# A change to a kernel

A Trainium2 kernel in raw Bass. Each change is traced through the code before it is run; then its result is given, and at the end why.

## The inputs

From the reference program:

~~~python
D_MODEL = 1024
BATCH = 1
SEQ = 128
DEPTH = 2
DEC_BATCH = 1
DEC_SEQ = 256
PAST_LEN = 128
GRID_W = 64
N_BRANCH = 4
BRANCH_W = D_MODEL // 4
POOL_GROUPS = 4
POOL_GC = BRANCH_W // POOL_GROUPS
POOL_WINDOWS = (2, 4, 8, 16)
DA_HEADS = 4
DA_HD = BRANCH_W // DA_HEADS
DA_D = DA_HD // 2
FT_GROUPS = 4
FT_GC = BRANCH_W // FT_GROUPS
MLA_HEADS = 4
MLA_NOPE = 64
MLA_ROPE = 32
MLA_V = 64
MLA_QK = MLA_NOPE + MLA_ROPE
Q_LORA = 192
KV_LORA = 128
FFN_HIDDEN = 2816
CONV_W = 3
ROPE_BASE = 10000.0
EPS = 1e-6
Q_BLOCK = 128
GATE_COLS = N_BRANCH * D_MODEL
POOL_COLS = BRANCH_W
DA_COLS = 3 * DA_HEADS * DA_HD
FT_COLS = BRANCH_W
MLA_COLS = Q_LORA + KV_LORA + MLA_ROPE
IN_COLS = GATE_COLS + POOL_COLS + DA_COLS + FT_COLS + MLA_COLS
IN_SPLITS = [GATE_COLS, GATE_COLS + POOL_COLS, GATE_COLS + POOL_COLS + DA_COLS,
             GATE_COLS + POOL_COLS + DA_COLS + FT_COLS]
kernel_name = 'hybrid_diffusion_prefix_trunk_step'
~~~

The reference program's inputs, by name, type and shape:

~~~text
x_prompt: float32 [1, 128, 1024]
x_sample: float32 [1, 256, 1024]
c: float32 [1, 1024]
c_ctx: float32 [1024]
cache_diff_k: float32 [1, 2, 128, 4, 64]
cache_diff_v: float32 [1, 2, 128, 4, 64]
cache_mla_ckv: float32 [1, 2, 128, 128]
cache_mla_krope: float32 [1, 2, 128, 32]
w_ada: float32 [2, 1024, 6144]
b_ada: float32 [2, 6144]
g_norm1: float32 [2, 1024]
g_norm2: float32 [2, 1024]
w_in: float32 [2, 1024, 5728]
pool_w: float32 [2, 4, 64, 64]
pool_scale: float32 [2, 256]
diff_qnorm: float32 [2, 32]
diff_knorm: float32 [2, 32]
diff_lambda: float32 [2, 4, 32]
diff_subln: float32 [2, 64]
mla_qa_norm: float32 [2, 192]
w_uq: float32 [2, 192, 384]
mla_kv_norm: float32 [2, 128]
w_ukv: float32 [2, 128, 512]
mla_qnorm: float32 [2, 96]
mla_knorm: float32 [2, 96]
w_branch: float32 [2, 4, 256, 1024]
w_out: float32 [2, 1024, 1024]
w_up: float32 [2, 1024, 5632]
conv_w: float32 [2, 3, 5632]
conv_b: float32 [2, 5632]
w_down: float32 [2, 2816, 1024]
~~~

## The kernel

This version passes the check below. Parts that the changes do not touch are left out, as marked.

~~~python
import math
from contextlib import ExitStack
import concourse.bass as bass
from concourse import mybir
F32 = mybir.dt.float32
F32R = mybir.dt.float32r
ACT = mybir.ActivationFunctionType
ALU = mybir.AluOpType
AX = mybir.AxisListType.X
P = 128
D = 1024
KD = D // P
DEPTH = 2
CTX, LAT, PAST = 128, 256, 128
L0 = CTX
TOK = CTX + LAT
GRID_W = 64
HEADS = 4
HD = 64
DAD = 32
QKW = 96
NOPE, ROPE, VW = 64, 32, 64
QL, KVL = 192, 128
FFN = 2816
FB = FFN // P
EPS = 1e-6
WINDOWS = (2, 4, 8, 16)
UNIT = KD * P
SLOTS = 4
U_MIX, U_GATE, U_BR, U_OUT, U_UP, U_DN = 13, 32, 8, 8, 2 * FB, 3 * KD
# ... lines 31 to 35 left out
UNITS = D0 + U_DN
SKIP = 7
ADA = 48
HEAD = 16
START_ADA = 6
WARM = 11
CHUNK = (1, 0, 2, 3, 4, 5)
ADA_ORDER = ([(0, q, k) for q in range(6) for k in range(KD)]
# ... lines 44 to 47 left out
ADA_AT = {unit: c for c, unit in enumerate(ADA_ORDER)}
ATTN_ADA = (HEAD + KD, 72)
MIX_ADA = (7, 9, 10, 11)
NORM_ADA = (40, 88)
UP_ADA, DOWN_ADA, HOLE_ADA = 48, 56, 64
RING = [*range(16, 40), *range(48, 64), *range(72, 88)]
ADA_STEP = ([0] * 12 + [2, 2, 2, 2, 0, 0, 2, 0, 2, 0, 2, 2],) * 2
ADA_TAIL = (0, 0)
MOD_STEP = {17: 3}
STRIP = 32
PREP_GATES = 8
SCORE_BANK = (2, 3, 6, 7)
UQ_BANK, UK_BANK = (3, 2, 6, 7), (2, 6, 7, 4)
FOURIER_BANK, POOL_BANK = (5, 2, 6), (3, 7)
STEPS = 24
MIX = ["xa0", "xa1", "q0", "q1", "k0", "k1", "xc0", "xc1", "v0", "v1", "cq", "ckv", "cqr"]
PJ = {n: i for i, n in enumerate(("xa0", "xa1", "xc0", "xc1", "q0", "q1", "k0", "k1", "cq", "ckv", "cqr"))}
SPLIT_ORDER = (0, 1, 4, 5, 2, 3, 6, 7)
SQUARES = 5
BRANCH = [(d, n) for d in range(2) for n in range(3)] + [(0, 3), (1, 3)] + [(d, n) for d in range(2, KD) for n in range(4)]
BRANCH_BANK = [(0, 1, 3, 6, 2, 4, 5)[use % 7] for use in range(len(BRANCH))]
OUT_BANK = (2, 5, 4, 0)
SUM_BANK = (4, 3)
GATED = 4
MERGED_AT = [BRANCH.index((d, 3)) + 1 for d in range(KD)]
HEAD_PARAMS = 8 + 8 + ADA
# ... lines 74 to 81 left out
PW = _n
SQUARED = ("q0", "q1", "k0", "k1", "cq", "ckv", "cqr")
CCOL = {n: (i * P, (i + 1) * P) for i, n in enumerate(("ones", "ident", "ones32", "ones64"))}
CCOL["dft"] = (4 * P, 6 * P)
CCOL["cos"] = (6 * P, 8 * P)
CCOL["sin"] = (8 * P, 10 * P)
CCOL["spread"] = (10 * P, 11 * P)
CW = 11 * P
ROTATE = [j ^ 8 for j in range(32)]
TP_C, TP_L = 0, 4 * CTX
TF_C = TP_L + 4 * 2 * LAT
TF_L = TF_C + 2 * CTX
TW = TF_L + 2 * 2 * LAT
HC = 2 * PAST + HEADS * HD + PAST + PAST
def mod_bank(layer, q):
    return (6, 0) if (layer, q) == (1, 2) else (7, 2 * P * (q % 2))
def score_bank(i, m):
    return SCORE_BANK[2 * (i % 2) + m] if i < 12 else SCORE_BANK[0]
def half(h):
    return slice(h % 2 * NOPE, h % 2 * NOPE + NOPE)
class Links:
    def __init__(self, eng, sem):
        self.eng, self.sem, self.n = eng, sem, 0
    def __call__(self, ins):
        self.n += 1
        return ins.then_inc(self.sem, 1)
    def wait(self, but=0):
        self.eng.wait_ge(self.sem, self.n - but)
def program(nc, stream, start_w, ada_w, start_ada, params, caches, consts, time_consts, x_in, cond,
            y_out, k_out, v_out, ckv_out, krope_out):
    ctx = ExitStack()
    with ctx:
        def tile(name, width, offset, dt=F32, parts=P):
            offset = -(-offset // 32) * 32
            return nc.alloc_sbuf_tensor_at(name, [parts, width], dt, offset=offset), offset + 4 * width
        def sem(name):
            return ctx.enter_context(nc.semaphore(name))
        def blocks(t, width=TOK):
            return t[:, :].rearrange("p (k t) -> p k t", t=width)
# ... lines 121 to 142 left out
        sc2_t, o = tile("scale2", 2 * KD, o)
        cond_t, o = tile("cond", 2 * KD, o)
        conds_t, o = tile("cond_silu", STRIP * KD, o)
        condx_t, o = tile("cond_raw", 2 * KD, o)
        sm, o = tile("small", 24, o)
        top = o
        gate_a, o = tile("gates_a", PREP_GATES * TOK, top)
        tail = o
        tc, o = tile("time_consts", TW, tail)
        rs_at = -(-o // 32) * 32
        rs_t, o = tile("rstd", 4 * (TOK + PAST), o)
        z_t, o = tile("pool_z", 3 * 2 * P, o)
        fa_t, o = tile("fourier_a", 3 * 4 * P, o)
        prep_end = o
        gate_b, o = tile("gates_b", (U_GATE - PREP_GATES) * TOK, tail)
        o = max(o, prep_end)
        first_at = o
        br_t, o = tile("branch", 8 * TOK, o)
        val_at = o
# ... lines 162 to 206 left out
        mhi, mlo, br, pj = blocks(mhi_t), blocks(mlo_t), blocks(br_t), blocks(pj_t)
# ... lines 208 to 218 left out
        branch_bank = [BRANCH_BANK[BRANCH.index((d, n))] for d in range(KD) for n in range(4)]
        ftmp = ft_t[:, :].rearrange("p (a n t) -> p a n t", a=2, n=4)
        gates = [blocks(gate_a)[:, g] if g < PREP_GATES else blocks(gate_b)[:, g - PREP_GATES]
                 for g in range(U_GATE)]
        rs = blocks(rs_t, TOK + PAST)
        exps = wide_t[:, 4 * TOK:4 * TOK + 4 * 384].rearrange("p (a m k) -> p a m k", a=2, m=2)
        pts = (pt_t[:, :], pj_t[:, PJ["cq"] * TOK:PJ["cq"] * TOK + 3 * P])
        pt = [t.rearrange("p (k q) -> p k q", q=P) for t in pts]
        rsn = rs_t[:, 0:TOK]
        zz, fa = blocks(z_t, 2 * P), blocks(fa_t, 4 * P)
        wb = [(whi[s][:, :].rearrange("p (k m) -> p k m", m=P), wlo[s][:, :].rearrange("p (k m) -> p k m", m=P))
              for s in range(SLOTS)]
        wv = [(whi[s][:, :].rearrange("p (k m) -> p k m", m=2 * P), wlo[s][:, :].rearrange("p (k m) -> p k m", m=2 * P))
              for s in range(SLOTS)]
        small = sm[:, :]
        EPSC, NEGLAM, GSUB = small[:, 0:1], small[:, 1:2], small[:, 2:3]
        def pc(name, a=0, b=None, p0=0, p1=P):
            lo, hi = PCOL[name]
            return par[p0:p1, lo + a:(hi if b is None else lo + b)]
        def cc(name, p0=0, p1=P, a=0, b=None):
            lo, hi = CCOL[name]
            return cn[p0:p1, lo + a:(hi if b is None else lo + b)]
        def strip(g):
            return slice(32 * g, 32 * g + 32)
        def head_sums():
            return cn[:, CCOL["ones32"][0]:CCOL["ones32"][1]:4]
        def head_spread(g):
            return cn[strip(g), CCOL["spread"][0]:CCOL["spread"][1]]
        def row_spread(g):
            return cn[strip(g), CCOL["ident"][0] + 32 * g:CCOL["ident"][0] + 32 * g + 1].to_broadcast([32, QKW])
        bank = [ctx.enter_context(nc.psum_tensor(f"bank{i}", [P, 512], F32)) for i in range(8)]
        RANGES = ((0, CTX, 0), (L0, TOK, 1))
        TILES = (0, L0, L0 + P)
# ... lines 252 to 273 left out
        lam_prod, lam_exp = sem("lam_prod_ready"), sem("lam_exp")
        psq, pss, prs = sem("prep_sq"), sem("prep_ss"), sem("prep_rstd")
        da_normed, ckv_normed, da_roped = sem("da_normed"), sem("ckv_normed"), sem("da_roped")
        uq_done, uq_out, uqsq, uqss, uqrs, uq_normed = (
            sem(n) for n in ("uq_done", "uq_out", "uq_sq", "uq_ss", "uq_rstd", "uq_normed"))
        da_spread, uq_spread, uk_spread = sem("da_spread"), sem("uq_spread"), sem("uk_spread")
        uk_done, uk_out, kr_copied, uksq, ukss, ukrs, uk_normed = (
            sem(n) for n in ("uk_done", "uk_out", "kr_copied", "uk_sq", "uk_ss", "uk_rstd", "uk_normed"))
        vm_done, vm_out, mla_roped = sem("vm_done"), sem("vm_out"), sem("mla_roped")
        tm1_done, tm1_out, tm2_done, tm2_out = sem("tm1_done"), sem("tm1_out"), sem("tm2_done"), sem("tm2_out")
        scores_done, nm_ready, exp_done, probs_ready, turned, turned_out, av_done, av_out = (
            sem(n) for n in ("scores_done", "negmax_ready", "exp_done", "probs_ready", "turned", "turned_out",
                             "av_done", "av_out"))
        subsq, subss, subrs, sub_out = sem("sub_sq"), sem("sub_ss"), sem("sub_rstd"), sem("sub_out")
        br_hi, br_lo = sem("branch_hi"), sem("branch_lo")
        br_done, gated_ready, merged_ready, mrg_hi, mrg_lo = (
            sem(n) for n in ("branch_done", "gated_ready", "merged_ready", "merged_hi", "merged_lo"))
        x1_ready, x2_ready = sem("x1_ready"), sem("x2_ready")
        tap1, conv_g, conv_v, mlp_tanh, mlp_full, mlp_hi, mlp_lo = (
            sem(n) for n in ("tap1", "conv_gate", "conv_val", "mlp_tanh", "mlp_full", "mlp_hi", "mlp_lo"))
        FROM = 1
        block = ctx.enter_context(nc.Block())
        @block.sync
        def _(sp):
            def load_ada(n):
                c = RING[n]
                sp.wait_ge(ada_done, max(RING[n - 2] + 1, HEAD) if n >= 2 else HEAD)
                sp.dma_start(ada[n % 2][:, :], ada_w[c - HEAD:c - HEAD + 1, :, :].rearrange("a p n -> (a p) n")).then_inc(ada_loaded[n % 2], 16)
            def load_norm_ada(l, n):
                c = NORM_ADA[l] + n
                sp.dma_start(norm_ada[n][:, :], ada_w[c - HEAD:c - HEAD + 1, :, :].rearrange("a p n -> (a p) n")
                             ).then_inc(norm_ada_loaded[n // 4], 16)
            def load_hole_ada(n):
                c = HOLE_ADA + n
                sp.dma_start(heada[:, n], ada_w[c - HEAD:c - HEAD + 1, :, :].rearrange("a p n -> (a p) n")
                             ).then_inc(hole_ada_loaded[n // 4], 16)
# ... lines 310 to 324 left out
            for l in range(DEPTH):
                def load_unit(u, i=0):
                    n = l * UNITS + i * SLOTS + u - SKIP
                    if n >= SLOTS:
                        sp.wait_ge(unit_done, FROM + SKIP + n - SLOTS + 1)
                    sp.dma_start(raw[n % SLOTS][:, :],
                                 stream[n:n + 1, :, :].rearrange("a p n -> (a p) n")
                                 ).then_inc(raw_loaded[n % SLOTS], 16)
                def load_params(c0, c1, done):
                    sp.dma_start(par[:, c0:c1], params[l:l + 1, :, c0:c1].rearrange("a p n -> (a p) n")).then_inc(done, 16)
# ... lines 335 to 345 left out
                if l == 0:
                    sp.wait_ge(unit_done, FROM + SKIP)
                sp.dma_start(tc[:, :], time_consts).then_inc(tc_loaded, 16)
                first_step = G0 + PREP_GATES
# ... lines 350 to 405 left out
        def _(pool):
            nc.gpsimd.memset(small[:, 0:1], EPS).then_inc(eps_ready, 1)
            own = Links(pool, pool_own)
            for l in range(DEPTH):
                def sum_squares(n):
                    at = (l * 2 + n - 1) * SQUARES
                    pool.wait_ge(sq_ready, at + 2)
                    own(nc.gpsimd.tensor_tensor(wide[:, 0:2, :], wide[:, 0:2, :], wide[:, 2:4, :], ALU.add))
                    pool.wait_ge(sq_ready, at + 3)
                    own(nc.gpsimd.tensor_tensor(wide[:, 4, :], wide[:, 4, :], wide[:, 5, :], ALU.add))
                    own.wait(1)
                    own(nc.gpsimd.tensor_tensor(wide[:, 0, :], wide[:, 0, :], wide[:, 1, :], ALU.add))
                    own.wait()
                    nc.gpsimd.tensor_tensor(wide[:, 0, :], wide[:, 0, :], wide[:, 4, :], ALU.add).then_inc(sq_summed, 1)
                if l > 0:
                    sum_squares(0)
                pool.wait_ge(da_normed, l * 4 + 4)
                pool.wait_ge(mix_out, (l + 1) * U_MIX)
                pool.dma_start(k_out[l:l + 1, :, :].rearrange("a p n -> (a p) n").rearrange("p (b t) -> p b t", t=CTX),
                               pj[:, PJ["k0"]:PJ["k1"] + 1, 0:CTX]).then_inc(stored, 16)
                pool.dma_start(v_out[l:l + 1, :, :].rearrange("a p n -> (a p) n"), val[:, 0, :]).then_inc(stored, 16)
                pool.dma_start(krope_out[l:l + 1, :, :].rearrange("a p n -> (a p) n"),
                               pj[NOPE:QKW, PJ["cqr"], 0:CTX]).then_inc(stored, 16)
                pool.wait_ge(ckv_normed, l + 1)
                pool.dma_start(ckv_out[l:l + 1, :, :].rearrange("a p n -> (a p) n"),
                               pj[:, PJ["ckv"], 0:CTX]).then_inc(stored, 16)
                pool.wait_ge(stored, l * 64 + 64)
                for d in range(KD):
                    g = gated[d % GATED]
                    pool.wait_ge(gated_ready, FROM + l * KD * 4 + MERGED_AT[d])
                    if d >= 4:
                        pool.wait_ge(mrg_lo, l * KD + d - 3)
                    own(nc.gpsimd.tensor_tensor(g[:, 0:2, :], g[:, 0:2, :], g[:, 2:4, :], ALU.add))
                    own.wait()
                    nc.gpsimd.tensor_tensor(msum[:, d % 4, :], g[:, 0, :], g[:, 1, :], ALU.add).then_inc(merged_ready, 1)
                sum_squares(1)
        @block.scalar
        def _(act):
            def A(out, in_, func, **kw):
                return nc.scalar.activation(out, in_, func, **kw)
            def logs():
                nc.scalar.preload_act_table_set("natural_log_exp_and_others")
            def tanhs():
                nc.scalar.preload_act_table_set("exp_and_others")
# ... lines 450 to 453 left out
            def square(k, n=2):
                A(wide[:, k:k + n, :], x[:, k:k + n, :], ACT.Square).then_inc(sq_ready, 1)
# ... lines 456 to 459 left out
            for l in range(DEPTH):
                def split(u, i=0):
                    n = l * UNITS + i * SLOTS + u - SKIP
                    s = n % SLOTS
                    act.wait_ge(raw_loaded[s], 16 * (n // SLOTS + 1))
                    if n >= SLOTS:
                        act.wait_ge(unit_done, FROM + SKIP + n - SLOTS + 1)
                    A(whi[s][:, :], raw[s][:, :], ACT.Copy).then_inc(hi_ready, 1)
                def rstds(items, after={}):
                    for i in range(len(items) + 1):
                        if i < len(items):
                            out, ss, width, ready, (semaphore, count) = items[i]
                            act.wait_ge(semaphore, count)
                            own(A(out, ss, ACT.Ln, scale=1.0 / width, bias=EPSC[0:out.shape[0]]))
                        if i >= 1:
                            out, ready = items[i - 1][0], items[i - 1][3]
                            own.wait(1 if i < len(items) else 0)
                            A(out, out, ACT.Exp, scale=-0.5).then_inc(ready, 1)
                        if i in after:
                            after[i]()
# ... lines 480 to 495 left out
                def start_high(j):
                    act.wait_ge(start_w_loaded[j], 16)
                    A(start_hi[j][:, :], start_raw[j][:, :], ACT.Copy).then_inc(start_w_hi, 1)
                norm(0)
                if l == 0:
                    for u in range(SKIP, SKIP + 3):
                        split(u)
                for u in range(U_MIX):
# ... lines 504 to 512 left out
                    if name in PJ:
                        rows = QKW if name == "cqr" else P
                        b = u if u < (3 if l else SKIP) else u % 2
                        A(pj[0:rows, PJ[name], :], bank[b][0:rows, 0:TOK], ACT.Copy).then_inc(mix_out, 1)
                    elif name == "v0":
                        A(val[:, 0:2, :], bank[u % 2][:, :].rearrange("p (t c) -> p t c", t=2), ACT.Copy).then_inc(mix_out, 1)
                    else:
                        A(val[:, 2, :], bank[u % 2][:, 0:2 * P], ACT.Copy).then_inc(mix_out, 1)
                    if name in SQUARED:
                        i, rows = SQUARED.index(name), NOPE if name == "cqr" else P
                        act.wait_ge(mix_out, l * U_MIX + u + 1)
                        A(wide[0:rows, i, :], pj[0:rows, PJ[name], :], ACT.Square).then_inc(psq, 1)
                def gate(g):
                    u = G0 + g
                    act.wait_ge(unit_done, FROM + l * UNITS + u + 1)
                    if g < PREP_GATES:
                        A(gates[g], bank[u % 2][:, 0:TOK], ACT.Copy).then_inc(gate_ready, 1)
                    else:
                        A(gates[g], bank[u % 2][:, 0:TOK], ACT.Tanh, scale=0.5).then_inc(gate_ready, 1)
# ... lines 532 to 536 left out
                for h in range(HEADS):
# ... lines 538 to 540 left out
                    act.wait_ge(uq_done, l * HEADS + h + 1)
                    A(qm[0:QKW, h, :], bank[4 + h][0:QKW, 0:TOK], ACT.Copy).then_inc(uq_out, 1)
                act.wait_ge(uq_out, (l + 1) * HEADS)
                A(wide[0:QKW, 0:4, :], qm[0:QKW, :, :], ACT.Square).then_inc(uqsq, 1)
                act.wait_ge(tm1_done, l * 5 + 1)
                A(zz[:, 0:2, :], bank[2][:, :].rearrange("p (t c) -> p t c", t=2), ACT.Copy).then_inc(tm1_out, 1)
                act.wait_ge(tm1_done, l * 5 + 2)
                A(zz[:, 2, :], bank[3][:, 0:2 * P], ACT.Copy).then_inc(tm1_out, 1)
                gate(2)
                split(G0 + 5)
                rstds([(rs_t[:, TOK:2 * TOK], bank[4][:, 0:TOK], QKW, uqrs, (uqss, l + 1))])
                act.wait_ge(vm_done, l * 2 + 1)
                A(vm[:, 0:2, :], bank[3][:, :].rearrange("p (t c) -> p t c", t=2), ACT.Copy).then_inc(vm_out, 1)
                act.wait_ge(uk_out, l * 5 + 1)
                act.wait_ge(kr_copied, (l + 1) * 2)
# ... lines 556 to 564 left out
                act.wait_ge(vm_done, l * 2 + 2)
                A(vm[:, 2:4, :], bank[3][:, :].rearrange("p (t c) -> p t c", t=2), ACT.Copy).then_inc(vm_out, 1)
                gate(5)
                split(G0 + 8)
                gate(6)
                split(G0 + 9)
                for t in range(3):
                    act.wait_ge(tm1_done, l * 5 + 3 + t)
                    A(fa[:, t, :], bank[FOURIER_BANK[t]][:, :], ACT.Copy).then_inc(tm1_out, 1)
                for b in range(2):
                    act.wait_ge(tm2_done, l * 4 + b + 1)
                    A(br[:, b, :], bank[POOL_BANK[b]][:, 0:TOK], ACT.Copy, scale=pc("pool_scale", b, b + 1)).then_inc(tm2_out, 1)
                gate(7)
                for b in range(2):
                    act.wait_ge(tm2_done, l * 4 + b + 3)
                    A(br[:, 4 + b, :], bank[4 + b][:, 0:TOK], ACT.Copy).then_inc(tm2_out, 1)
                tanhs()
                def turn_out(i):
                    act.wait_ge(turned, l * STEPS + i + 1)
                    act.wait_ge(av_done, FROM + l * STEPS // 2 + i // 2)
                    n = P if (i // 4) % 3 == 0 else 3 * P
                    A(pts[i % 2][:, 0:n], bank[4][:, 0:n], ACT.Copy).then_inc(turned_out, 1)
                def split_branch(n):
                    b = SPLIT_ORDER[n]
                    A(branch_hi[b], br[:, b, :], ACT.Copy).then_inc(br_hi, 1)
                for i in range(STEPS):
                    if i >= 2:
# ... lines 592 to 595 left out
                    c = 8 + 8 * (i % 2)
                    for m in range(maps):
                        ins = A(exps[:, i % 2, m, 0:n], bank[score_bank(i, m)][:, 0:n], ACT.Exp,
                                scale=DAD ** -0.5 if i < 12 else QKW ** -0.5,
                                bias=small[:, c + 2 + m:c + 3 + m], accum_out=small[:, c + 4 + m:c + 5 + m])
                    ins.then_inc(exp_done, 1)
                    split(G0 + PREP_GATES + i + 2)
                    if 2 <= i < 6:
                        if i == 2:
                            act.wait_ge(tm2_out, (l + 1) * 4)
                        split_branch(i - 2)
                    if i in (19, 20):
                        act.wait_ge(sub_out, (l + 1) * 2)
                        split_branch(i - 15)
                    if i < PREP_GATES:
                        act.wait_ge(gate_ready, l * U_GATE + i + 1)
                        A(gates[i], gates[i], ACT.Tanh, scale=0.5)
                    if i == 16:
                        logs()
# ... lines 615 to 618 left out
                    if i == 14:
                        act.wait_ge(av_out, FROM + l * 6 + 3)
                        A(wide[:, 0:2, :], br[:, 2:4, :], ACT.Square).then_inc(subsq, 1)
                turn_out(STEPS - 2)
                split(B0 + 2)
# ... lines 624 to 629 left out
                for d in range(KD + 1):
# ... lines 631 to 634 left out
                    if d >= 1:
                        act.wait_ge(merged_ready, l * KD + d)
                        A(mhi[:, d - 1, :], msum[:, (d - 1) % 4, :], ACT.Copy, scale=0.5).then_inc(mrg_hi, 1)
                for d in range(KD - 1):
                    if d in (2, 4, 6):
# ... lines 640 to 650 left out
                for i in range(FB // 2):
                    for j in range(2):
# ... lines 653 to 667 left out
                        A(ghi[:, i * 2 + j, :], f[:, 3, :],
                          ACT.Copy).then_inc(mlp_hi, 1)
                for u in range(3, U_DN + 1):
                    if u < U_DN:
# ... lines 672 to 684 left out
        def _(dve):
            V = nc.vector
            setup = sem("setup")
            V.memset(conds_t[:, :], 0.0).then_inc(setup, 1)
            dve.wait_ge(cond_exp, 1)
            V.tensor_scalar(condx, condx, 1.0, None, ALU.add).then_inc(setup, 1)
            dve.wait_ge(setup, 2)
            V.reciprocal(condx, condx).then_inc(setup, 1)
# ... lines 693 to 700 left out
            for h in range(2):
# ... lines 702 to 706 left out
                V.tensor_tensor(wide[:, 4 * h:4 * h + 2, :], wide[:, 4 * h:4 * h + 2, :], wide[:, 4 * h + 2:4 * h + 4, :],
                                ALU.add).then_inc(start_sq_sum, 1)
            own = Links(dve, dve_own)
            for l in range(DEPTH):
                def split(u, i=0):
                    n = l * UNITS + i * SLOTS + u - SKIP
                    s = n % SLOTS
                    dve.wait_ge(hi_ready, n + 1)
                    V.tensor_tensor(wlo[s][:, :], raw[s][:, :], whi[s][:, :].bitcast(F32), ALU.subtract).then_inc(lo_ready, 1)
                def low(out, full, high):
                    return V.tensor_tensor(out, full, high.bitcast(F32), ALU.subtract)
# ... lines 718 to 733 left out
                def scales(out, k0, gain):
                    own.wait()
                    own(V.scalar_tensor_tensor(out, mod[:, k0:k0 + KD, :], 1.0,
                                               pc(gain).unsqueeze(2).to_broadcast([P, KD, 2]), ALU.add, ALU.mult))
# ... lines 738 to 755 left out
                def start_low(j):
                    dve.wait_ge(start_w_hi, j + 1)
                    V.tensor_tensor(start_lo[j][:, :], start_raw[j][:, :], start_hi[j][:, :].bitcast(F32), ALU.subtract
                                    ).then_inc(start_w_lo, 1)
# ... lines 760 to 797 left out
                def lambdas():
                    lam = pc("lam").rearrange("p (a b d) -> p a b d", a=2, b=2)
                    lp = lamp_t[:, :].rearrange("p (a d) -> p a d", a=2)
                    dve.wait_ge(par_loaded, 32 * l + 32)
                    own(V.tensor_tensor(lp, lam[:, :, 0, :], lam[:, :, 1, :], ALU.mult))
                    own.wait()
                    V.reduce_sum(small[:, 4:6], lp, AX).then_inc(lam_prod, 1)
                    dve.wait_ge(lam_exp, l + 1)
                    own(V.tensor_tensor(small[:, 1:2], small[:, 7:8], small[:, 6:7], ALU.subtract))
                    own.wait()
                    own(V.tensor_tensor(NEGLAM, NEGLAM, pc("lam_init"), ALU.subtract))
                    own(V.tensor_tensor(GSUB, pc("subln"), pc("one_minus_init"), ALU.mult))
                for u in range(1 if l else SKIP + 1, U_MIX):
# ... lines 811 to 818 left out
                    if u == U_MIX - 1:
# ... lines 820 to 822 left out
                        for i, (n0, n1) in enumerate((("q0", "q1"), ("k0", "k1"))):
# ... lines 824 to 831 left out
                            own.wait()
                            V.tensor_tensor(xs, xs, tmp, ALU.add).then_inc(da_roped, 1)
                dve.wait_ge(prs, l * 3 + 2)
                r = pj[:, PJ["ckv"], :]
# ... lines 836 to 891 left out
                def attention_out(i):
                    n, c0 = (2 if i < 12 else 6), TILES[(i // 4) % 3]
                    dve.wait_ge(av_done, FROM + (l * STEPS + i + 1) // 2)
                    V.tensor_copy(br[:, n:n + 2, c0:c0 + P],
                                  bank[5][:, 0:2 * P].rearrange("p (b t) -> p b t", b=2)).then_inc(av_out, 1)
                def low_branch(n):
                    b = SPLIT_ORDER[n]
                    dve.wait_ge(br_hi, l * 8 + n + 1)
                    low(brl[:, b, :], br[:, b, :], branch_hi[b]).then_inc(br_lo, 1)
                def maxima(i):
                    maps = 2 if i < 12 else 1
                    n = P if (i // 4) % 3 == 0 else 3 * P
                    c = 8 + 8 * (i % 2)
                    dve.wait_ge(scores_done, l * STEPS + i + 1)
                    for m in range(maps):
                        own(V.reduce_max(small[:, c + m:c + m + 1], bank[score_bank(i, m)][:, 0:n], AX))
                    own.wait()
                    V.tensor_scalar(small[:, c + 2:c + 2 + maps], small[:, c:c + maps],
                                    -(DAD if i < 12 else QKW) ** -0.5, None, ALU.mult).then_inc(nm_ready, 1)
# ... lines 911 to 949 left out
                def merged_low(d):
                    dve.wait_ge(mrg_hi, l * KD + d + 1)
                    V.scalar_tensor_tensor(mlo[:, d, :], msum[:, d % 4, :], 0.5, mhi[:, d, :].bitcast(F32),
                                           ALU.mult, ALU.subtract).then_inc(mrg_lo, 1)
# ... lines 954 to 976 left out
                def residual(d, b, gate0, done):
                    for a, e, c in RANGES:
                        ins = V.scalar_tensor_tensor(x[:, d, a:e], bank[b][:, a:e], mod[:, gate0 + d, c:c + 1], x[:, d, a:e],
                                                     ALU.mult, ALU.add)
                    ins.then_inc(done, 1)
# ... lines 982 to 1037 left out
        def _(pe):
            T = nc.tensor
            def modulate(w, c):
                at, q, k = ADA_ORDER[c]
                b, c0 = mod_bank(at, q)
                n = 2 * P
                for strip in range(4):
                    p0 = STRIP * strip
                    ins = T.matmul(bank[b][p0:p0 + STRIP, c0:c0 + n], conds[:, k, :], w[:, strip * n:(strip + 1) * n],
                                   start=k == 0, stop=k == KD - 1)
                ins.then_inc(ada_done, 1)
            def ring_ada(c0, c1):
                for c in range(c0, c1):
                    at, q, k = ADA_ORDER[c]
                    n = RING.index(c)
                    if k == 0 and (at, q) != (1, 2):
                        pe.wait_ge(mod_read, FROM + 6 * at + q)
                    pe.wait_ge(ada_loaded[n % 2], 16 * (n // 2 + 1))
                    modulate(ada[n % 2], c)
            def norm_units(l):
                pe.wait_ge(mod_read, FROM + 6 * l + 5)
                for n in range(KD):
                    if n % 4 == 0:
                        pe.wait_ge(norm_ada_loaded[n // 4], 64 * (l + 1))
                    modulate(norm_ada[n], NORM_ADA[l] + n)
            def hole_units():
                for n in range(KD):
                    if n % 4 == 0:
                        pe.wait_ge(hole_ada_loaded[n // 4], 64)
                    modulate(heada[:, n], HOLE_ADA + n)
            pe.wait_ge(ones_loaded, 16)
            for l in range(DEPTH):
                def unit_ready(u, i=0):
                    n = l * UNITS + i * SLOTS + u - SKIP
                    pe.wait_ge(hi_ready, n + 1)
                    pe.wait_ge(lo_ready, n + 1)
                def dense(out, u, ws, hi, lo, first=True, last=True):
                    s = (l * UNITS + u - SKIP) % SLOTS
                    n = len(ws)
                    for k, w in enumerate(ws):
                        T.matmul(out, wb[s][0][:, w, :], hi[k], start=first and k == 0, stop=False)
                        T.matmul(out, wb[s][0][:, w, :], lo[k], start=False, stop=False)
                        ins = T.matmul(out, wb[s][1][:, w, :], hi[k], start=False, stop=last and k == n - 1)
                    return ins
                HI = [ahi[:, k, :] for k in range(KD)]
                LO = [alo[:, k, :] for k in range(KD)]
# ... lines 1084 to 1100 left out
                def square_sums(n):
                    out, at = bank[SUM_BANK[n]][:, 0:TOK], (l * 2 + n - 1) * SQUARES
                    pe.wait_ge(sq_summed, l * 2 + n)
                    T.matmul(out, cc("ones"), wide[:, 0, :], start=True, stop=False)
                    pe.wait_ge(sq_ready, at + SQUARES - 1)
                    T.matmul(out, cc("ones"), wide[:, KD - 2, :], start=False, stop=False)
                    pe.wait_ge(sq_ready, at + SQUARES)
                    T.matmul(out, cc("ones"), wide[:, KD - 1, :], start=False, stop=True).then_inc(ss_done, 1)
                def start_squares():
                    for _ in range(WARM):
                        T.matmul(bank[6][:, 0:P], cc("ones"), cc("ones"), start=True, stop=True)
                    for h in range(2):
                        pe.wait_ge(start_sq_sum, h + 1)
                        for k in (4 * h, 4 * h + 1):
                            ins = T.matmul(bank[4][:, 0:TOK], cc("ones"), wide[:, k, :], start=k == 0, stop=k == 5)
                    ins.then_inc(ss_done, 1)
                def start_modulate(j):
                    w = start_ada_buf[j % START_ADA]
                    pe.wait_ge(start_ada_loaded[j % START_ADA], 16 * (j // START_ADA + 1))
                    if j >= 1:
                        pe.wait_ge(start_read, j)
                    n = 2 * STRIP
                    for k in range(KD):
                        for strip in range(4):
                            p0, c = STRIP * strip, (k * 4 + strip) * n
                            ins = T.matmul(bank[7][p0:p0 + STRIP, j * n:(j + 1) * n], conds[:, k, :], w[:, c:c + n],
                                           start=k == 0, stop=k == KD - 1)
                    ins.then_inc(ada_done, 2)
                def start_products(j):
                    pe.wait_ge(start_w_lo, j + 1)
                    pe.wait_ge(norm_lo, j + 1)
                    for u in range(SKIP):
                        out = bank[u][:, 0:TOK]
                        wh, wl = start_hi[j][:, u * P:(u + 1) * P], start_lo[j][:, u * P:(u + 1) * P]
                        T.matmul(out, wh, HI[j], start=j == 0, stop=False)
                        T.matmul(out, wh, LO[j], start=False, stop=False)
                        ins = T.matmul(out, wl, HI[j], start=False, stop=j == KD - 1)
                        if j == KD - 1:
                            ins.then_inc(unit_done, 1)
# ... lines 1140 to 1168 left out
                for u in range(3 if l else SKIP, U_MIX):
                    if MIX[u] == "v0":
                        values(u)
                    elif MIX[u] in PJ:
# ... lines 1173 to 1178 left out
                        if u == U_MIX - 2:
                            pe.wait_ge(prs, l * 3 + 1)
                            for i in range(4):
                                T.matmul(bank[2 + i][:, 0:TOK], head_spread(i), rs_t[strip(i), 0:TOK],
                                         start=True, stop=True).then_inc(da_spread, 1)
                        unit_ready(u)
                        pe.wait_ge(mix_out, l * U_MIX + u - 1 if l or u > SKIP else 2)
                        dense(bank[u % 2][:, 0:TOK], u, range(KD), HI, LO).then_inc(unit_done, 1)
                    if l == 0 and MIX[u] != "v1" and u + (MIX[u] == "v0") in MIX_ADA:
                        c = HEAD + 2 * MIX_ADA.index(u + (MIX[u] == "v0"))
                        ring_ada(c, c + 2)
                def gate(g):
                    u = G0 + g
                    unit_ready(u)
                    if g < 2:
                        pe.wait_ge(mix_out, (l + 1) * U_MIX - 1 + g)
                    else:
                        pe.wait_ge(gate_ready, l * U_GATE + g - 1)
                    dense(bank[u % 2][:, 0:TOK], u, range(KD), HI, LO).then_inc(unit_done, 1)
                gate(0)
                pe.wait_ge(mod_read, FROM + 6 * l + 3)
                pe.wait_ge(psq, l * 7 + 7)
                T.matmul(bank[7][:, 0:TOK], cc("ones"), wide[:, 5, :], start=True, stop=True).then_inc(pss, 1)
                T.matmul(bank[6][:, 0:TOK], cc("ones"), wide[:, 4, :], start=True, stop=False)
                T.matmul(bank[6][:, 0:TOK], cc("ones", 0, NOPE), wide[0:NOPE, 6, :], start=False, stop=True).then_inc(pss, 1)
                gate(1)
                pe.wait_ge(prs, (l + 1) * 3)
# ... lines 1206 to 1209 left out
                for h in range(HEADS):
                    T.matmul(bank[4 + h][0:QKW, 0:TOK], pc("w_uq_b", h * QKW, (h + 1) * QKW, 0, NOPE), pj[0:NOPE, PJ["cqr"], :],
                             start=False, stop=True).then_inc(uq_done, 1)
                for t, c0 in enumerate(TILES):
                    for b in range(2):
# ... lines 1215 to 1221 left out
                def latent_values(t):
                    src = ca[:, 512:512 + PAST] if t == 3 else pj[:, PJ["ckv"], TILES[t]:TILES[t] + P]
                    return T.matmul(bank[3][:, (t % 2) * 256:(t % 2) * 256 + 256].rearrange("p (h c) -> p h c", h=HEADS),
                                    src, wk[:, :, NOPE:], start=True, stop=True)
# ... lines 1226 to 1238 left out
                for h in range(HEADS):
                    T.matmul(bank[4 + h // 2][half(h), 0:TOK], wk[:, h, 0:NOPE], pj[:, PJ["ckv"], :],
                             start=True, stop=True).then_inc(uk_done, 1)
                pe.wait_ge(vm_out, l * 2 + 1)
                pe.wait_ge(uk_out, l * 5 + 1)
                for h in range(HEADS):
                    T.matmul(bank[UQ_BANK[h]][0:QKW, 0:TOK], row_spread(h), rs_t[strip(h), TOK:2 * TOK],
                             start=True, stop=True).then_inc(uq_spread, 1)
                gate(4)
                pe.wait_ge(uksq, (l + 1) * 2)
# ... lines 1249 to 1252 left out
                T.matmul(bank[5][0:QKW, :], cc("ones", 0, QKW, 0, QKW), wide_t[0:QKW, 4 * TOK:4 * TOK + 512],
                         start=True, stop=True).then_inc(ukss, 1)
                pe.wait_ge(uq_normed, l * HEADS + 1)
                latent_values(2)
# ... lines 1257 to 1260 left out
                for h in range(HEADS):
                    T.matmul(bank[UK_BANK[h]][0:QKW, 0:TOK], row_spread(h), rs_t[strip(h), 2 * TOK:3 * TOK],
                             start=True, stop=True).then_inc(uk_spread, 1)
                gate(6)
                pe.wait_ge(ukrs, (l + 1) * 2)
# ... lines 1266 to 1283 left out
                            c = TP_L + (g * 2 + t) * LAT
                            ins = T.matmul(bank[POOL_BANK[b]][r:r + HD, L0:TOK], zz[:, 1 + t, g * HD:(g + 1) * HD],
                                           tc[:, c:c + LAT], start=t == 0, stop=t == 1)
                    ins.then_inc(tm2_done, 1)
                gate(7)
                pe.wait_ge(tm1_out, (l + 1) * 5)
                pe.wait_ge(uk_normed, l * 5 + 4)
                for b in range(2):
                    for q in range(2):
                        T.matmul(bank[4 + b][:, 0:CTX], fa[:, 0, (2 * b + q) * P:(2 * b + q + 1) * P],
                                 tc[:, TF_C + q * CTX:TF_C + (q + 1) * CTX], start=q == 0, stop=q == 1)
                    for t in range(2):
                        for q in range(2):
                            c = TF_L + (q * 2 + t) * LAT
                            ins = T.matmul(bank[4 + b][:, L0:TOK], fa[:, 1 + t, (2 * b + q) * P:(2 * b + q + 1) * P],
                                           tc[:, c:c + LAT], start=t == 0 and q == 0, stop=t == 1 and q == 1)
                    ins.then_inc(tm2_done, 1)
                pe.wait_ge(tm2_out, l * 4 + 2)
                pe.wait_ge(da_roped, FROM + (l + 1) * 2)
                def pair_scores(i):
                    qt, b = (i // 4) % 3, i % 4 // 2
                    q0 = TILES[qt]
                    if i >= 1:
                        pe.wait_ge(exp_done, l * STEPS + i)
                    rows = [slice(r * DAD, (r + 1) * DAD) for r in range(4)]
                    qs = [pj[r, PJ["q0"] + b, q0:q0 + P] for r in rows]
                    for r in range(4):
                        keys = pj[rows[r], PJ["k0"] + b, 0:CTX] if qt == 0 else pj[rows[r], PJ["k0"] + b, L0:TOK]
                        ins = T.matmul(bank[SCORE_BANK[r]][:, 0:CTX if qt == 0 else LAT], qs[r], keys, start=True, stop=True)
                    if qt:
                        for r in range(4):
                            ins = T.matmul(bank[SCORE_BANK[r]][:, LAT:LAT + PAST], qs[r], ca[rows[r], b * PAST:(b + 1) * PAST],
                                           start=True, stop=True)
                    ins.then_inc(scores_done, 2)
                def scores(i):
                    qt, h = (i // 4) % 3, i % 4
                    q0 = TILES[qt]
                    pe.wait_ge(exp_done, l * STEPS + i)
                    q, out = qm[0:QKW, h, q0:q0 + P], bank[score_bank(i, 0)]
                    if qt == 0:
                        ins = T.matmul(out[:, 0:P], q, km[0:QKW, h, 0:CTX], start=True, stop=True)
                    else:
                        T.matmul(out[:, 0:LAT], q, km[0:QKW, h, L0:TOK], start=True, stop=True)
                        ins = T.matmul(out[:, LAT:LAT + PAST], q, kmp[0:QKW, h, :], start=True, stop=True)
                    ins.then_inc(scores_done, 1)
                def turn(i):
                    pe.wait_ge(probs_ready, l * STEPS + i + 1)
                    pe.wait_ge(turned_out, FROM + l * STEPS + i)
                    n = 1 if (i // 4) % 3 == 0 else 3
                    for k in range(n):
                        ins = T.transpose(bank[4][:, k * P:(k + 1) * P], exps[:, i % 2, 0, k * P:(k + 1) * P], cc("ident"))
                    ins.then_inc(turned, 1)
# ... lines 1336 to 1353 left out
                for i in range(STEPS):
                    if i == 12:
                        pe.wait_ge(uk_normed, (l + 1) * 5)
                    if i == 16:
                        pe.wait_ge(mla_roped, FROM + (l + 1) * 4)
                    if i >= 12:
                        scores(i)
                    elif i % 2 == 0:
                        pair_scores(i)
                    if i == 2:
                        pe.wait_ge(tm2_out, (l + 1) * 4)
                    if i >= 2:
                        turn(i - 2)
                    if i == 16:
                        pe.wait_ge(subsq, l + 1)
                        for b in range(2):
                            T.matmul(bank[(6, 3)[b]][:, 0:TOK], cc("ones64"), wide[:, b, :], start=True, stop=True).then_inc(subss, 1)
                    gate(PREP_GATES + i)
                    if i >= 3 and i % 2 == 1:
                        weigh(i - 2)
# ... lines 1374 to 1400 left out
                MH = [mhi[:, k, :] for k in range(KD)]
                ML = [mlo[:, k, :] for k in range(KD)]
# ... lines 1403 to 1438 left out
def _constants():
# ... lines 1440 to 1442 left out
    def put(name, a):
        cn[:a.shape[0], CCOL[name][0]:CCOL[name][0] + a.shape[1]] = a
# ... lines 1445 to 1455 left out
    for name, fn in (("cos", np.cos), ("sin", np.sin)):
# ... lines 1457 to 1459 left out
        put(name, np.tile(np.concatenate([s * rows, rows, s * cols, cols]), (4, 1)))
    tc = np.zeros((P, TW), f)
    for n_tok, p0, f0 in ((CTX, TP_C, TF_C), (LAT, TP_L, TF_L)):
        tt = np.arange(n_tok)
        tiles = n_tok // P
        for g, w in enumerate(WINDOWS):
            lo, hi = np.clip(tt - w // 2, 0, n_tok), np.clip(tt + w // 2, 0, n_tok)
            m = ((tt[:, None] >= lo[None, :]) & (tt[:, None] < hi[None, :])) / (hi - lo)[None, :] - np.eye(n_tok)
            for k in range(tiles):
                c = p0 + (g * tiles + k) * n_tok
                tc[:, c:c + n_tok] = m[k * P:(k + 1) * P]
        ang = 2 * np.pi * (np.outer(tt, tt) % n_tok) / n_tok
        s = 1.0 / math.sqrt(n_tok * HD)
        for q, m in enumerate((np.cos(ang) * s, -np.sin(ang) * s)):
            for k in range(tiles):
                c = f0 + (q * tiles + k) * n_tok
                tc[:, c:c + n_tok] = m[k * P:(k + 1) * P]
    return cn, tc
def kernel(**inputs):
    import numpy as np
    import concourse.bacc as bacc
    from concourse.bass_utils import run_bass_kernel_spmd
    w = {k: np.asarray(v) for k, v in inputs.items()}
    f = np.float32
    def units(a, n):
        k = a.shape[0] // P
        return a.reshape(k, P, n, P).transpose(2, 1, 0, 3).reshape(n, P, k * P)
# ... lines 1487 to 1490 left out
    for l in range(DEPTH):
# ... lines 1492 to 1515 left out
        def put(name, a):
            a = np.asarray(a)
            par[l, :a.shape[0], PCOL[name][0]:PCOL[name][0] + a.shape[1]] = a
# ... lines 1519 to 1524 left out
        put("qn", np.tile(w["diff_qnorm"][l], 4)[:, None])
        put("kn", np.tile(w["diff_knorm"][l], 4)[:, None])
        put("subln", np.tile(w["diff_subln"][l], 2)[:, None])
# ... lines 1528 to 1561 left out
    args = {k: nc.dram_tensor(k, v.shape, F32, kind="ExternalInput").ap() for k, v in arrays.items()}
    args |= {k: nc.dram_tensor(k, v, F32, kind="ExternalOutput").ap() for k, v in outs.items()}
# ... lines 1564 to 1574 left out
~~~

## The check

Each version is built for the chip and then run in the instruction-level simulator with its race detector on. The run must end, and the outputs must be finite and agree with the reference within bounds. A version can fail by a data race, a semaphore race, a deadlock, NaN or inf, wrong values, a read of memory that it has not written, or a refusal by the build. The simulator fills memory that was never written with NaN and refuses most reads of bytes that still belong to an earlier tile.

## Change 1, to the kernel above

~~~diff
--- before.py
+++ after.py
@@ -90,8 +90,9 @@
 ROTATE = [j ^ 8 for j in range(32)]
 TP_C, TP_L = 0, 4 * CTX
 TF_C = TP_L + 4 * 2 * LAT
-TF_L = TF_C + 2 * CTX
-TW = TF_L + 2 * 2 * LAT
+HALF_C, HALF_L = CTX // 2 + 1, LAT // 2 + 1
+TF_L = TF_C + 2 * HALF_C
+TW = TF_L + 2 * 2 * HALF_L
 HC = 2 * PAST + HEADS * HD + PAST + PAST
 def mod_bank(layer, q):
     return (6, 0) if (layer, q) == (1, 2) else (7, 2 * P * (q % 2))
@@ -280,6 +281,7 @@
         uk_done, uk_out, kr_copied, uksq, ukss, ukrs, uk_normed = (
             sem(n) for n in ("uk_done", "uk_out", "kr_copied", "uk_sq", "uk_ss", "uk_rstd", "uk_normed"))
         vm_done, vm_out, mla_roped = sem("vm_done"), sem("vm_out"), sem("mla_roped")
+        fourier_read, fourier_out = sem("fourier_read"), sem("fourier_out")
         tm1_done, tm1_out, tm2_done, tm2_out = sem("tm1_done"), sem("tm1_out"), sem("tm2_done"), sem("tm2_out")
         scores_done, nm_ready, exp_done, probs_ready, turned, turned_out, av_done, av_out = (
             sem(n) for n in ("scores_done", "negmax_ready", "exp_done", "probs_ready", "turned", "turned_out",
@@ -430,6 +432,15 @@
                 pool.dma_start(ckv_out[l:l + 1, :, :].rearrange("a p n -> (a p) n"),
                                pj[:, PJ["ckv"], 0:CTX]).then_inc(stored, 16)
                 pool.wait_ge(stored, l * 64 + 64)
+                for b in range(2):
+                    pool.wait_ge(fourier_read, l * 2 + b + 1)
+                    even, odd, out = fa[:, b, 0:256], fa[:, b, 256:512], br[:, 4 + b, :]
+                    for c, t, n in ((0, 0, CTX), (HALF_C, L0, LAT)):
+                        h = n // 2
+                        nc.gpsimd.tensor_tensor(out[:, t:t + h + 1], even[:, c:c + h + 1], odd[:, c:c + h + 1], ALU.add
+                                                ).then_inc(fourier_out, 1)
+                        nc.gpsimd.tensor_tensor(out[:, t + n - 1:t + h:-1], even[:, c + 1:c + h], odd[:, c + 1:c + h], ALU.subtract
+                                                ).then_inc(fourier_out, 1)
                 for d in range(KD):
                     g = gated[d % GATED]
                     pool.wait_ge(gated_ready, FROM + l * KD * 4 + MERGED_AT[d])
@@ -577,7 +588,7 @@
                 gate(7)
                 for b in range(2):
                     act.wait_ge(tm2_done, l * 4 + b + 3)
-                    A(br[:, 4 + b, :], bank[4 + b][:, 0:TOK], ACT.Copy).then_inc(tm2_out, 1)
+                    A(fa[:, b, :], bank[4 + b][:, :], ACT.Copy).then_inc(fourier_read, 1)
                 tanhs()
                 def turn_out(i):
                     act.wait_ge(turned, l * STEPS + i + 1)
@@ -602,7 +613,8 @@
                     split(G0 + PREP_GATES + i + 2)
                     if 2 <= i < 6:
                         if i == 2:
-                            act.wait_ge(tm2_out, (l + 1) * 4)
+                            act.wait_ge(tm2_out, (l + 1) * 2)
+                            act.wait_ge(fourier_out, (l + 1) * 8)
                         split_branch(i - 2)
                     if i in (19, 20):
                         act.wait_ge(sub_out, (l + 1) * 2)
@@ -1290,15 +1302,16 @@
                 pe.wait_ge(uk_normed, l * 5 + 4)
                 for b in range(2):
                     for q in range(2):
-                        T.matmul(bank[4 + b][:, 0:CTX], fa[:, 0, (2 * b + q) * P:(2 * b + q + 1) * P],
-                                 tc[:, TF_C + q * CTX:TF_C + (q + 1) * CTX], start=q == 0, stop=q == 1)
-                    for t in range(2):
-                        for q in range(2):
-                            c = TF_L + (q * 2 + t) * LAT
-                            ins = T.matmul(bank[4 + b][:, L0:TOK], fa[:, 1 + t, (2 * b + q) * P:(2 * b + q + 1) * P],
-                                           tc[:, c:c + LAT], start=t == 0 and q == 0, stop=t == 1 and q == 1)
+                        c = q * 256
+                        T.matmul(bank[4 + b][:, c:c + HALF_C], fa[:, 0, (2 * b + q) * P:(2 * b + q + 1) * P],
+                                 tc[:, TF_C + q * HALF_C:TF_C + (q + 1) * HALF_C], start=True, stop=True)
+                        for t in range(2):
+                            k = TF_L + (q * 2 + t) * HALF_L
+                            ins = T.matmul(bank[4 + b][:, c + HALF_C:c + HALF_C + HALF_L],
+                                           fa[:, 1 + t, (2 * b + q) * P:(2 * b + q + 1) * P],
+                                           tc[:, k:k + HALF_L], start=t == 0, stop=t == 1)
                     ins.then_inc(tm2_done, 1)
-                pe.wait_ge(tm2_out, l * 4 + 2)
+                pe.wait_ge(tm2_out, (l + 1) * 2)
                 pe.wait_ge(da_roped, FROM + (l + 1) * 2)
                 def pair_scores(i):
                     qt, b = (i // 4) % 3, i % 4 // 2
@@ -1361,7 +1374,7 @@
                     elif i % 2 == 0:
                         pair_scores(i)
                     if i == 2:
-                        pe.wait_ge(tm2_out, (l + 1) * 4)
+                        pe.wait_ge(fourier_read, (l + 1) * 2)
                     if i >= 2:
                         turn(i - 2)
                     if i == 16:
@@ -1471,9 +1484,10 @@
         ang = 2 * np.pi * (np.outer(tt, tt) % n_tok) / n_tok
         s = 1.0 / math.sqrt(n_tok * HD)
         for q, m in enumerate((np.cos(ang) * s, -np.sin(ang) * s)):
+            h = n_tok // 2 + 1
             for k in range(tiles):
-                c = f0 + (q * tiles + k) * n_tok
-                tc[:, c:c + n_tok] = m[k * P:(k + 1) * P]
+                c = f0 + (q * tiles + k) * h
+                tc[:, c:c + h] = m[k * P:(k + 1) * P, 0:h]
     return cn, tc
 def kernel(**inputs):
     import numpy as np
~~~

### Trace

1. Diff, in order.
 - Constants: HALF_C = 65, HALF_L = 129. TF_L becomes TF_C + 130, and TW becomes 2560 + 130 + 516 = 3206 (was 3840), which moves `rs_t`, `z_t` and `fa_t` down.
 - New semaphores `fourier_read`, `fourier_out`.
 - Pool: four `tensor_tensor` per b pair over the two ranges, reading `fa[:, b]` and writing `br[:, 4 + b]`.
 - Scalar: the copy out of banks 4 and 5 now goes to `fa[:, b, :]`, 512 columns, and increments `fourier_read`.
 - Scalar at i == 2: waits `tm2_out` (l+1)*2 and `fourier_out` (l+1)*8.
 - PE: half-width Fourier matmuls into banks 4 and 5, then `tm2_out` (l+1)*2. At i == 2 it waits `fourier_read` (l+1)*2.
 - `_constants`: only the first h columns of the cos and sin matrices are stored.

2. Is the arithmetic right? Column n-t of the cos matrix equals column t, and the -sin column changes sign. So out[t] = even[t] + odd[t], and out[n-t] = even[t] - odd[t]. For CTX, h = 64: the add writes 0..64. The subtract writes slice `127:64:-1`, i.e. 127 down to 65, 63 elements, from even[1:64], also 63. The pairing 127 with 1 and 65 with 63 is correct. For LAT, t = 128 and h = 128: the add writes 128..256 from columns 65..193. The subtract writes 383 down to 257, 127 elements, from 66..192. All 384 columns are covered once, and the values agree.

3. Are tables and matmul columns consistent? For CTX, q = 0 uses TF_C..+65 and q = 1 uses +65..+130. For LAT, `TF_L + (q * 2 + t) * HALF_L` matches the fill `f0 + (q * tiles + k) * h` with tiles = 2. The last end is TF_L + 516 = TW. Bank columns are 0..64 and 65..193 for q = 0, and 256..320 and 321..449 for q = 1. Each output stays within one bank. The groups in a bank are opened and closed one after another, so a later `start=True` clearing written bits over the bank × quadrants hurts no open group: each t-pair is contiguous, and clearing leaves data in place, as the Trainium skill's PSUM page says.

4. New operands. Pool reads and writes only SBUF (`fa`, `br`), so the ban on PSUM for that engine is met. Each core handles its own partitions, and the new ops have no dependence on one another across partitions. The negative free step has equal counts on all three operands.

5. Semaphore counts. `tm2_out` now rises only for the two pool-branch copies: 2 per layer. PE waits 2 then 4, and Scalar waits 2 then 4. But the printed pool-branch wait on `tm2_done` is `l * 4 + b + 1`, and PE still raises 4 per layer, so it is unchanged. `fourier_read`: 2 per layer, Pool waits l*2+b+1. `fourier_out`: 4 per b, 8 per layer. Counts agree.

6. Could it deadlock? Pool reaches the new loop after `stored` l*64+64, whose sources (`mix_out`, `da_normed`, `ckv_normed`) precede the Fourier stage. It then needs `fourier_read`, raised before `tanhs()`. Scalar's wait at i == 2 needs Pool only. PE's wait at i == 2 needs Scalar copies issued before the attention loop. There is no cycle.

7. Does the moved `fa` survive Pool's read? `gate_b` overlays the area. With TW = 3206, `fa` starts about 3206 + 2048 + 768 = 6022 words past `tail`, inside gate block 15, i.e. gate 23. Gates that high are copied well after i == 2, where Scalar has waited for all 8 `fourier_out`. The old readers of `tc` are finished at `tm2_done` 4. This closes.

8. The destination of the Scalar copy: who else uses `fa[:, b, :]` then? The three `fa` tiles hold the stage-one results. PE's loop:
 - b = 0: CTX matmuls read `fa[:, 0, 0:128]` and `fa[:, 0, 128:256]`; LAT reads `fa[:, 1..2, 0:256]`. Its last matmul raises `tm2_done` to l*4+3.
 - b = 1: CTX matmuls read `fa[:, 0, 256:384]` (q = 0) and `fa[:, 0, 384:512]` (q = 1); LAT reads `fa[:, 1..2, 256:512]`. Its last matmul raises `tm2_done` to l*4+4.
 Scalar, b = 0: `act.wait_ge(tm2_done, l * 4 + b + 3)` passes at l*4+3, and `A(fa[:, b, :], bank[4 + b][:, :], ACT.Copy)` writes `fa[:, 0, 0:512]`. That range includes columns 256..511, which PE's b = 1 CTX matmuls still have to read.

9. Does some other wait order them? Before the copy Scalar runs `gate(7)`, whose `unit_done` comes from PE's gate 7, issued before the Fourier loop, so it says nothing about b = 1. The wait at l*4+3 covers only matmuls through b = 0. PE has no wait between b = 0 and b = 1, and no Scalar increment gates b = 1. Nothing orders the copy after the b = 1 reads or before them. In layer 0: the copy is released at `tm2_done` = 3, while PE reads `fa[:, 0, 256:512]` on the way to 4. In the old code the destination was `br[:, 4]`, which PE did not read there. Layer 1 repeats it at 7 and 8. The copy for b = 1 waits for l*4+4 and writes `fa[:, 1, :]` with all PE reads finished, so only b = 0 is exposed.

10. Does actual timing rescue it? The b = 1 CTX reads come right after the increment and may finish early, so values may well be right. The TensorE page gives program order for matmuls on their own queue, not order against Scalar. A detector that goes by the semaphores sees an unordered write and read of the same bytes. The q = 1 CTX read sits behind three other b = 1 matmuls (q = 0 CTX and two LAT), widening the overlap.

11. Full-bank read. `bank[4 + b][:, :]` also reads columns 194..255 and 450..511, which this stage does not write. In bank 5 the first-stage Fourier output covers all 512 on 128 partitions, since Scalar copied `bank[FOURIER_BANK[0]][:, :]`. In bank 4 every printed writer stops at column TOK = 384, so 450..511 may hold the NaN fill in layer 0. Lines such as 1249 to 1252 are left out, so this stays open. Pool never reads those columns of `fa`, so through Pool no output NaN follows. It is a second, less settled fault in the same instruction.

12. PSUM reuse: turn(0) writes bank 4 at i == 2 after `fourier_read` (l+1)*2, and weigh comes later, so Scalar's copies precede both.

13. Weighing: the unordered write of `fa[:, 0, 256:512]` against PE's b = 1 reads exists on every schedule and rests on printed lines. The unwritten bank 4 columns rank second because hidden writers may cover them. The forecast is a data race reported on `fa` in layer 0.

Verdict before the run: it fails with a data race (chance of passing: 4 in 100).

### Result

The version read memory that it had not written, or went out of bounds.

~~~text
RuntimeError: Attempt to read data for psum tensor bank4 (id: 5) accessed memory that's partially uninitialized
~~~

## Trying a fix

Step 11 found this fault. The read of `bank4` is Scalar's b = 0 copy from `bank[4 + b][:, :]`; columns 450..511, past both 194-column results, are likely the uninitialized part. The write into `fa[:, 0]` that steps 8 and 9 left unordered needs a later wait as well.

~~~diff
--- before.py
+++ after.py
@@ -588,6 +588,8 @@
                 gate(7)
                 for b in range(2):
-                    act.wait_ge(tm2_done, l * 4 + b + 3)
-                    A(fa[:, b, :], bank[4 + b][:, :], ACT.Copy).then_inc(fourier_read, 1)
+                    act.wait_ge(tm2_done, (l + 1) * 4)
+                    A(fa[:, b, :].rearrange("p (q c) -> p q c", q=2)[:, :, 0:HALF_C + HALF_L],
+                      bank[4 + b][:, :].rearrange("p (q c) -> p q c", q=2)[:, :, 0:HALF_C + HALF_L],
+                      ACT.Copy).then_inc(fourier_read, 1)
                 tanhs()
                 def turn_out(i):
~~~

Each copy now reads columns 0..193 and 256..449, exactly what the Fourier matmuls write and Pool uses. Waiting for `(l + 1) * 4` orders both copies after every PE read of `fa`; PE reaches that count without needing `fourier_read`, so no cycle arises. All increments keep their counts. What remains is the moved `rs_t`, `z_t` and `fa_t` against left-out users of `rs_at`, and left-out waits on `tm2_out`. These risks look small. Chance of passing: 84 in 100.

The patched version passed the check.

The run confirms that the patched version passes in the simulator (not run on a chip). The patch cures the fault for the check: the junk columns are no longer read. The message names no columns, but the printed code leaves only some of 450..511. Of the columns that the patch no longer reads, 194..255 had been written on all partitions by `start_squares`, through `bank[4][:, 0:TOK]`. The wait was not tested alone; it gives up the overlap of Scalar's b = 0 copy with PE's b = 1 matmuls. A separate destination would keep that overlap. The forecast's "without needing `fourier_read`" holds only within one layer.

## Why change 1 failed

The rule that decides the case comes from the check: a PSUM read may not include data that was never written, whether or not a later instruction uses it. Before the change, both Fourier copies took `bank[4 + b][:, 0:TOK]`, exactly the range that the full-width matmuls had written.

This read in itself would not harm a chip. The Trainium skill's PSUM page says banks keep what an earlier kernel left, and Pool takes only the first 194 columns of each 256-column half.

The ordering fault of steps 8 and 9 has its own rule: a write must be ordered after every earlier read of its bytes. The old destination `br[:, 4 + b, :]` met it, because PE did not read it there.

On a chip. Only the checker objects to the read itself; the unordered write of steps 8 and 9, which also stores the junk columns where PE's b = 1 matmul may still read them, could change the result on a chip (not run).

The trace in hindsight. Step 11 reached the cause and then ranked it too low. It noted that in bank 4 "every printed writer stops at column TOK = 384, so 450..511 may hold the NaN fill". It then leaned on Pool never reading those columns, although the check refuses the read itself. Step 13 put the fault second because unseen code might fill the columns, while the printed writers pointed the other way: `start_squares`, the `uq_done` and `uk_done` products and `turn` all stay within 384, and the Fourier matmuls of this change end at 449.

The race of steps 8 and 9 is sound by the code, but the message does not report it, and no run tested it alone. The patched version does not have it, because both copies now wait for the layer's last `tm2_done`. Step 13 should not have placed that race ahead of an invalid source read in the very same instruction.

To carry over. When a change copies a whole PSUM bank out, list the columns that any instruction has written by then against the copied ones, since the check refuses a column that was never written even if no later instruction uses it. When the copy lands in a buffer that a matmul loop reads, check that its wait covers the loop's last read of the bytes that the copy writes.
